# Head pipeline of the mLSTM output-gate phase moved one weight block earlier, with the last head's z blocks adapted, across the scalar, vector and tensor engine programs

A Trainium2 kernel in raw Bass, reviewed for correctness before it was run.

## The reference

~~~python
import jax, jax.numpy as jnp
from jax import lax
import numpy as np
D_MODEL = 2048
BATCH = 1
SEQ = 512
DEPTH = 2
N_META = 16
N_MIXERS = 2
EPS = 1e-6
A_INNER = 2 * D_MODEL
A_HEADS = 8
A_HEAD_IN = A_INNER // A_HEADS
A_DV = A_HEAD_IN
A_DQK = A_HEAD_IN // 2
A_CONV = 4
A_CHUNK = 64
B_HEAD_DIM = 128
B_HEADS = D_MODEL // B_HEAD_DIM
B_INNER = B_HEADS * B_HEAD_DIM
B_QBLOCK = 128
N_A = (DEPTH + 1) // 2
N_B = DEPTH // 2
kernel_name = 'hybrid_mlstm_fox_meta'
def _rmsnorm(x, g):
    xf = x.astype(jnp.float32)
    y = xf * lax.rsqrt(jnp.mean(xf * xf, axis=-1, keepdims=True) + EPS)
    return (y * g.astype(jnp.float32)).astype(x.dtype)
def _causal_conv(x, w, b):
    y = lax.conv_general_dilated(x, w[:, None, :].astype(x.dtype), window_strides=(1,),
                                 padding=[(A_CONV - 1, 0)],
                                 dimension_numbers=('NWC', 'WIO', 'NWC'),
                                 feature_group_count=x.shape[-1])
    return y + b.astype(x.dtype)
def _mlstm_chunk(carry, inp):
    C, n, m = carry
    q, k, v, ig, lf = inp
    L = q.shape[-2]
    b = jnp.cumsum(lf, axis=-1)
    causal = jnp.tril(jnp.ones((L, L), dtype=bool))
    dmat = jnp.where(causal, b[..., :, None] - b[..., None, :] + ig[..., None, :], -jnp.inf)
    m_state = b + m[..., None]
    m_t = jnp.maximum(m_state, jnp.max(dmat, axis=-1))
    s_state = jnp.exp(m_state - m_t)
    w = jnp.exp(dmat - m_t[..., None]) * jnp.einsum('bhtd,bhsd->bhts', q, k)
    num = s_state[..., None] * jnp.einsum('bhtd,bhde->bhte', q, C) + jnp.einsum('bhts,bhse->bhte', w, v)
    den = s_state * jnp.einsum('bhtd,bhd->bht', q, n) + jnp.sum(w, axis=-1)
    h = num / jnp.maximum(jnp.abs(den), jnp.exp(-m_t))[..., None]
    g_end = b[..., -1]
    decay = g_end[..., None] - b + ig
    m_new = jnp.maximum(g_end + m, jnp.max(decay, axis=-1))
    s_old = jnp.exp(g_end + m - m_new)
    w_end = jnp.exp(decay - m_new[..., None])
    C_new = s_old[..., None, None] * C + jnp.einsum('bhs,bhsd,bhse->bhde', w_end, k, v)
    n_new = s_old[..., None] * n + jnp.einsum('bhs,bhsd->bhd', w_end, k)
    return (C_new, n_new, m_new), h
def _mlstm_mixer(xn, w_in, conv_w, conv_b, w_q, w_k, w_v, w_gate, b_gate, head_norm, skip, w_out):
    Bsz, T, _ = xn.shape
    proj = xn @ w_in
    x_m, o_pre, z = jnp.split(proj, 3, axis=-1)
    x_c = jax.nn.silu(_causal_conv(x_m, conv_w, conv_b))
    xc_h = x_c.reshape(Bsz, T, A_HEADS, A_HEAD_IN)
    xm_h = x_m.reshape(Bsz, T, A_HEADS, A_HEAD_IN)
    q = jnp.einsum('bthe,hed->bhtd', xc_h, w_q)
    k = jnp.einsum('bthe,hed->bhtd', xc_h, w_k)
    v = jnp.einsum('bthe,hed->bhtd', xm_h, w_v)
    nqk = A_HEADS * A_DQK
    gw_q = w_gate[:nqk].reshape(A_HEADS, A_DQK, 2 * A_HEADS)
    gw_k = w_gate[nqk:2 * nqk].reshape(A_HEADS, A_DQK, 2 * A_HEADS)
    gw_v = w_gate[2 * nqk:].reshape(A_HEADS, A_DV, 2 * A_HEADS)
    gates = (jnp.einsum('bhtd,hdg->btg', q, gw_q) + jnp.einsum('bhtd,hdg->btg', k, gw_k)
             + jnp.einsum('bhtd,hdg->btg', v, gw_v) + b_gate).astype(jnp.float32)
    ig = jnp.transpose(gates[..., :A_HEADS], (0, 2, 1))
    lf = jnp.transpose(jax.nn.log_sigmoid(gates[..., A_HEADS:]), (0, 2, 1))
    qf = q.astype(jnp.float32) * (A_DQK ** -0.5)
    kf = k.astype(jnp.float32)
    vf = v.astype(jnp.float32)
    carry0 = (jnp.zeros((Bsz, A_HEADS, A_DQK, A_DV), jnp.float32),
              jnp.zeros((Bsz, A_HEADS, A_DQK), jnp.float32),
              jnp.zeros((Bsz, A_HEADS), jnp.float32))
    carry, h_meta = _mlstm_chunk(carry0, (qf[:, :, :N_META], kf[:, :, :N_META], vf[:, :, :N_META],
                                          ig[:, :, :N_META], lf[:, :, :N_META]))
    nc = (T - N_META) // A_CHUNK
    def to_chunks(a):
        r = a[:, :, N_META:]
        r = r.reshape(a.shape[0], a.shape[1], nc, A_CHUNK, *a.shape[3:])
        return jnp.moveaxis(r, 2, 0)
    xs = (to_chunks(qf), to_chunks(kf), to_chunks(vf), to_chunks(ig), to_chunks(lf))
    _, h_real = lax.scan(_mlstm_chunk, carry, xs)
    h_real = jnp.moveaxis(h_real, 0, 2).reshape(Bsz, A_HEADS, T - N_META, A_DV)
    h = jnp.concatenate([h_meta, h_real], axis=2)
    h = jnp.transpose(h, (0, 2, 1, 3)) * jax.nn.sigmoid(o_pre.astype(jnp.float32)).reshape(Bsz, T, A_HEADS, A_DV)
    h = h * lax.rsqrt(jnp.mean(h * h, axis=-1, keepdims=True) + EPS)
    h = h.reshape(Bsz, T, A_INNER) * head_norm.astype(jnp.float32)
    y = (h + skip.astype(jnp.float32) * x_c.astype(jnp.float32)) * jax.nn.silu(z.astype(jnp.float32))
    return y.astype(xn.dtype) @ w_out
def _fox_block(qb, cq, qpos, k, v, ck, kpos):
    s = jnp.einsum('bhqd,bhkd->bhqk', qb, k).astype(jnp.float32) * (B_HEAD_DIM ** -0.5)
    s = s + (cq[..., :, None] - ck[..., None, :])
    s = jnp.where(kpos[None, :] <= qpos[:, None], s, -jnp.inf)
    p = jax.nn.softmax(s, axis=-1)
    return jnp.einsum('bhqk,bhkd->bhqd', p.astype(v.dtype), v)
def _fox_mixer(xn, w_in, b_f, q_norm, k_norm, w_out):
    Bsz, T, _ = xn.shape
    proj = xn @ w_in
    q, k, v, f_pre, z = jnp.split(proj, [B_INNER, 2 * B_INNER, 3 * B_INNER, 3 * B_INNER + B_HEADS], axis=-1)
    def heads(a):
        return jnp.transpose(a.reshape(Bsz, T, B_HEADS, B_HEAD_DIM), (0, 2, 1, 3))
    q = _rmsnorm(heads(q), q_norm)
    k = _rmsnorm(heads(k), k_norm)
    v = heads(v)
    logf = jnp.transpose(jax.nn.log_sigmoid((f_pre + b_f).astype(jnp.float32)), (0, 2, 1))
    c = jnp.cumsum(logf, axis=-1)
    kpos = jnp.arange(T)
    meta_pos = jnp.arange(N_META)
    o_meta = _fox_block(q[:, :, :N_META], c[:, :, :N_META], meta_pos,
                        k[:, :, :N_META], v[:, :, :N_META], c[:, :, :N_META], meta_pos)
    nb = (T - N_META) // B_QBLOCK
    q_r = jnp.moveaxis(q[:, :, N_META:].reshape(Bsz, B_HEADS, nb, B_QBLOCK, B_HEAD_DIM), 2, 0)
    c_r = jnp.moveaxis(c[:, :, N_META:].reshape(Bsz, B_HEADS, nb, B_QBLOCK), 2, 0)
    pos_r = (N_META + jnp.arange(T - N_META)).reshape(nb, B_QBLOCK)
    o_r = lax.map(lambda blk: _fox_block(blk[0], blk[1], blk[2], k, v, c, kpos), (q_r, c_r, pos_r))
    o_r = jnp.moveaxis(o_r, 0, 2).reshape(Bsz, B_HEADS, T - N_META, B_HEAD_DIM)
    o = jnp.concatenate([o_meta, o_r], axis=2)
    o = jnp.transpose(o, (0, 2, 1, 3)).reshape(Bsz, T, B_INNER)
    y = o.astype(jnp.float32) * jax.nn.silu(z.astype(jnp.float32))
    return y.astype(xn.dtype) @ w_out
def setup_inputs(seed: int = 0) -> dict:
    key = jax.random.key(seed)
    ks = jax.random.split(key, 24)
    nrm = jax.random.normal
    f32 = jnp.float32
    x = nrm(ks[0], (BATCH, SEQ, D_MODEL), f32)
    meta_tokens = nrm(ks[1], (N_META, D_MODEL), f32)
    a_norm = 1.0 + 0.02 * nrm(ks[2], (N_A, D_MODEL), f32)
    a_w_in = nrm(ks[3], (N_A, D_MODEL, 3 * A_INNER), f32) * D_MODEL ** -0.5
    a_conv_w = nrm(ks[4], (N_A, A_CONV, A_INNER), f32) * A_CONV ** -0.5
    a_conv_b = 0.02 * nrm(ks[5], (N_A, A_INNER), f32)
    a_w_q = nrm(ks[6], (N_A, A_HEADS, A_HEAD_IN, A_DQK), f32) * A_HEAD_IN ** -0.5
    a_w_k = nrm(ks[7], (N_A, A_HEADS, A_HEAD_IN, A_DQK), f32) * A_HEAD_IN ** -0.5
    a_w_v = nrm(ks[8], (N_A, A_HEADS, A_HEAD_IN, A_DV), f32) * A_HEAD_IN ** -0.5
    gate_in = 2 * A_HEADS * A_DQK + A_HEADS * A_DV
    a_w_gate = nrm(ks[9], (N_A, gate_in, 2 * A_HEADS), f32) * gate_in ** -0.5
    b_in = 0.1 * nrm(ks[10], (N_A, A_HEADS), f32)
    b_fg = jnp.linspace(3.0, 6.0, A_HEADS, dtype=f32)[None, :] + 0.1 * nrm(ks[11], (N_A, A_HEADS), f32)
    a_b_gate = jnp.concatenate([b_in, b_fg], axis=-1)
    a_head_norm = 1.0 + 0.02 * nrm(ks[12], (N_A, A_INNER), f32)
    a_skip = 1.0 + 0.02 * nrm(ks[13], (N_A, A_INNER), f32)
    a_w_out = nrm(ks[14], (N_A, A_INNER, D_MODEL), f32) * A_INNER ** -0.5
    b_norm = 1.0 + 0.02 * nrm(ks[15], (N_B, D_MODEL), f32)
    b_w_in = nrm(ks[16], (N_B, D_MODEL, 4 * B_INNER + B_HEADS), f32) * D_MODEL ** -0.5
    b_b_f = 3.0 + 0.5 * nrm(ks[17], (N_B, B_HEADS), f32)
    b_q_norm = 1.0 + 0.02 * nrm(ks[18], (N_B, B_HEAD_DIM), f32)
    b_k_norm = 1.0 + 0.02 * nrm(ks[19], (N_B, B_HEAD_DIM), f32)
    b_w_out = nrm(ks[20], (N_B, B_INNER, D_MODEL), f32) * B_INNER ** -0.5
    final_norm = 1.0 + 0.02 * nrm(ks[21], (D_MODEL,), f32)
    return {'x': x, 'meta_tokens': meta_tokens,
            'a_norm': a_norm, 'a_w_in': a_w_in, 'a_conv_w': a_conv_w, 'a_conv_b': a_conv_b,
            'a_w_q': a_w_q, 'a_w_k': a_w_k, 'a_w_v': a_w_v, 'a_w_gate': a_w_gate, 'a_b_gate': a_b_gate,
            'a_head_norm': a_head_norm, 'a_skip': a_skip, 'a_w_out': a_w_out,
            'b_norm': b_norm, 'b_w_in': b_w_in, 'b_b_f': b_b_f, 'b_q_norm': b_q_norm,
            'b_k_norm': b_k_norm, 'b_w_out': b_w_out, 'final_norm': final_norm}
def reference(x, meta_tokens, a_norm, a_w_in, a_conv_w, a_conv_b, a_w_q, a_w_k, a_w_v, a_w_gate,
              a_b_gate, a_head_norm, a_skip, a_w_out, b_norm, b_w_in, b_b_f, b_q_norm, b_k_norm,
              b_w_out, final_norm):
    Bsz = x.shape[0]
    meta = jnp.broadcast_to(meta_tokens[None].astype(x.dtype), (Bsz, N_META, D_MODEL))
    h = jnp.concatenate([meta, x], axis=1)
    for i in range(DEPTH):
        j = i // N_MIXERS
        if i % N_MIXERS == 0:
            h = h + _mlstm_mixer(_rmsnorm(h, a_norm[j]), a_w_in[j], a_conv_w[j], a_conv_b[j],
                                 a_w_q[j], a_w_k[j], a_w_v[j], a_w_gate[j], a_b_gate[j],
                                 a_head_norm[j], a_skip[j], a_w_out[j])
        else:
            h = h + _fox_mixer(_rmsnorm(h, b_norm[j]), b_w_in[j], b_b_f[j], b_q_norm[j],
                               b_k_norm[j], b_w_out[j])
    return _rmsnorm(h, final_norm)[:, N_META:]
_drawn_inputs = setup_inputs
def setup_inputs(seed=0):
    import zlib
    import numpy as np
    out = dict(_drawn_inputs(seed))
    spreads = {}
    factors = {'a_conv_b': 3.274,
     'a_head_norm': 5.773,
     'a_skip': 8.0,
     'b_norm': 8.0,
     'b_q_norm': 8.0,
     'b_k_norm': 8.0,
     'final_norm': 2.764}
    for name, (base, spread) in spreads.items():
        noise = np.random.default_rng([zlib.crc32(name.encode()), seed]).standard_normal(out[name].shape)
        drawn = base * np.exp(spread * noise) if base else spread * noise
        out[name] = __import__('jax').numpy.asarray(drawn.astype(out[name].dtype))
    for name, factor in factors.items():
        out[name] = (out[name] * factor).astype(out[name].dtype)
    return out
~~~

## The kernel before

This version passed the check below.

Parts that the change does not touch are left out, as marked.

~~~python
from contextlib import ExitStack
import concourse.bass as bass
from concourse import mybir
F32 = mybir.dt.float32
F32R = mybir.dt.float32r
ALU = mybir.AluOpType
ACT = mybir.ActivationFunctionType
AX_X = mybir.AxisListType.X
ds = bass.ds
P = 128
BANK = 512
def hybrid_trunk(nc, xt, xq, slots, weights, gate_weights, params, a_b_gate, b_b_f, sizes, out):
    SEQ, META, D, AI, AH, DV, DQK, NG, BH, BD, TAPS = sizes
    T = META + SEQ
    HT = T // 2
    HS = SEQ // 2
    KT = D // P
    CT = DV // P
    QT = DQK // P
    M0, M1, M2 = (slice(32 * i, 32 * i + META) for i in range(3))
    MROWS = 64 + META
    W_AFTER = 5
    X_PARTS = 4
    HK = KT // 2
    SLOT = HK * P
    PRODUCTS = 7
    EPS = 1e-6
    S_TILES = [(0, META)] + [(META + P * i, P) for i in range(SEQ // P)]
    NS = len(S_TILES)
    NT = SEQ // P
    E_OFF = [sum(T - s for s, _ in S_TILES[:j]) for j in range(NS + 1)]
    assert (T, KT, CT, QT, BD, NG) == (528, 16, 4, 2, P, 2 * AH) and AI == AH * DV
    A2_0 = 2 * AH
    Z_LAST = A2_0 + AH * CT
# ... lines 35 to 38 left out
    BLOCKS = B2_0 + KT
    PAIRS = (AH - 1) * CT
    PRODUCTS_ALL = HK + PRODUCTS * PAIRS
    def prod(n, i):
        return n * PRODUCTS + (HK + i)
    FIRST_LOADS = [HK // 4] * 4
# ... lines 45 to 47 left out
    FT = AI // P
    C_CW, C_CB = 0, TAPS * FT
    C_HN, C_SK = C_CB + FT, C_CB + 2 * FT
    C_AN = C_SK + FT
    C_BN = C_AN + KT
    C_FN = C_BN + KT
    C_QN, C_KN = C_FN + KT, C_FN + KT + 1
    NPAR = C_KN + 1
    with ExitStack() as ctx:
        def sb(name, shape, dt=F32, scope=ctx):
            return scope.enter_context(nc.sbuf_tensor(name, shape, dt))
# ... lines 59 to 63 left out
        def sem(name):
            return ctx.enter_context(nc.semaphore(name))
        def dram(name, shape):
            return nc.dram_tensor(name, shape, F32).ap()
# ... lines 68 to 73 left out
        x21_d = nc.dram_tensor("x21_scratch", [P, 2 * HK * HT], F32R).ap()
# ... lines 75 to 79 left out
        XH = sb("xh", [P, KT, T], F32R, sx)
        XL = sb("xl", [P, KT, T], F32R, sx)
# ... lines 82 to 90 left out
        QUARTERS = ((A11, A12), (A21, A22))
# ... lines 92 to 126 left out
        OPERANDS = (A11, S1, S2, A12, S3, S4, A22)
# ... lines 128 to 165 left out
        Y = sb("y", [P, BH, SEQ], scope=s4)
        QR = sb("q_raw", [P, SEQ], scope=s4)
        KR = sb("k_raw", [P, T], scope=s4)
        VT = sb("v_t", [P, T], scope=s4)
# ... lines 170 to 173 left out
        SS = [rtmp, sb("scores1", [P, T], scope=s4)]
        PR = sb("probs", [P, NT, T], scope=s4)
        PTh, PTl = (sb(f"probs_t_{n}", [P, 4 * NT - 3, P], F32R, s4) for n in ("high", "low"))
        PM = sb("probs_t_meta", [MROWS, SEQ], F32R, s4)
# ... lines 178 to 192 left out
        mm = [ctx.enter_context(nc.psum_tensor(f"mm{i}", [P, 2 * BANK], F32)) for i in range(2)]
        ax = [ctx.enter_context(nc.psum_tensor(f"ax{i}", [P, 2 * BANK], F32)) for i in range(2)]
        def halves(ps, n=HT, rows=P):
            return ps[0:rows, :].rearrange("p (a n) -> p a n", a=2)[:, :, 0:n]
        def two(ap):
            return ap.rearrange("p (a n) -> p a n", a=2)
        PT_ORDER = (0, 1, 2, NT, 3)
# ... lines 200 to 207 left out
        SCORES_AT = ((ax[0], 0), (ax[1], 0), (ax[1], BANK), (ax[0], 0), (ax[0], BANK))
# ... lines 209 to 355 left out
        def _(pool):
# ... lines 357 to 452 left out
            def load_tile(h, c, gate=True):
                at = ds(h * (CT * T) + c * T, T)
                pool.dma_start(xcb[c % 2][:, :], xc_d[:, at]).then_inc(xc_loaded[c % 2], 16)
                if gate:
                    pool.dma_start(zgb[c % 2][:, :], zg_d[:, at]).then_inc(zg_loaded[c % 2], 16)
            def sum_squares_a2(h):
                for c in range(1, CT):
# ... lines 460 to 462 left out
                    pool.tensor_tensor(rtmp[:, :], sq[0][:, :] if c == 1 else rtmp[:, :], sq[c % 2][:, :],
                                       ALU.add).then_inc(ss2_ready, 1)
            def tiles_y(h, hp, last=False):
                for c in range(CT):
                    pool.wait_ge(y_ready, h * CT + (c + 1))
                    if c < 2:
                        load_tile(h, c + 2, not last)
                    elif not last:
                        load_tile(h + 1, c - 2, not (isinstance(h, int) and h == AH - 2))
                    pool.dma_start(y_d[:, ds(h * (CT * T) + c * T, T)], OTs[hp][:, c, :]).then_inc(y_stored[c % 2], 16)
            def sum_squares(r, w):
                pool.memset(rtmp[:, 0:w], 0.0).then_inc(ss_ready, 2)
# ... lines 475 to 484 left out
            pool.wait_ge(grow, 9)
            pool.dma_start(negm_d, gr["negm"][:, :]).then_inc(grow_stored, 16)
            pool.wait_ge(grow_stored, 16)
            load_negm(0)
            pool.wait_ge(gexp, 3)
            pool.dma_start(floor_d, gr["floor"][:, :]).then_inc(grow_stored, 16)
            pool.wait_ge(grow_stored, 32)
            load_floor(0)
            for c in range(2):
                load_tile(0, c)
            def head_a2(h, hp):
                first = isinstance(h, int) and h == 0
                if not first:
# ... lines 498 to 542 left out
        def _(act):
            def round_w(b, par_):
                if isinstance(b, int) and b >= BLOCKS:
                    return
# ... lines 547 to 551 left out
                if not (isinstance(b, int) and b < 2):
                    act.wait_ge(blk_done, b - 1)
                act.activation(w_hi[par_][:, :], w_raw[par_][:, :], ACT.Copy).then_inc(w_hi_ready, 1)
            def inv_sqrt(src, dst, scale, tmp, n, view, ln, done):
                act.activation(view(tmp), src, ACT.Ln, bias=eps_t[:, 0:1], scale=scale).then_inc(ln, 1)
                act.wait_ge(ln, n)
                act.activation(dst, tmp, ACT.Exp, scale=-0.5).then_inc(done, 1)
            act.dma_start(par[:, :], params).then_inc(par_loaded, 16)
            act.dma_start(bf[:, :], b_b_f.rearrange("a g -> g a")).then_inc(par_loaded, 16)
# ... lines 561 to 582 left out
            for j in range(KT):
                act.wait_ge(x_loaded[j // 2 * X_PARTS // HK], 16)
                if j >= 2:
                    act.wait_ge(sum0_ready, j - 1)
                act.activation(two(sq[j % 2][:, :]), x0[:, j % 2 * 2:j % 2 * 2 + 2, j // 2, :], ACT.Square).then_inc(sq0_ready, 1)
            for s in range(2):
                round_first(s)
# ... lines 590 to 608 left out
            for j, ps in enumerate((mm[0], mm[1], ax[0], ax[1])):
                act.activation(two(pad[j][:, TAPS - 1:]), halves(ps), ACT.Copy).then_inc(ev_first, 1)
            def job_ready(n, p):
                if isinstance(n, int) and n < 0:
# ... lines 613 to 618 left out
            def affine_tile(n, x, p, c):
                job_ready(n, p)
                wait(act, tile_done[p], n + 2)
                act.activation(conv[p][:, :], pad[c + p][:, TAPS - 1:], ACT.Identity,
                               bias=par[:, ds(x * 2 + (C_CB + p), 1)],
                               scale=par[:, ds(x * 2 + (C_CW + (TAPS - 1) * FT + p), 1)]).then_inc(affine, 1)
            def tanh_tile(n, x, p, c):
                wait(act, res_stored[p], n * 16 + 32)
# ... lines 627 to 629 left out
                else:
                    job_ready(n, p)
                    src = pad[c + p][:, TAPS - 1:]
                act.activation(res[p][:, :], src, ACT.Tanh, scale=0.5).then_inc(th_ready, 1)
            def pair(n, c, half):
                more = not (isinstance(n, int) and n == PAIRS - 1)
# ... lines 636 to 664 left out
            def high_xc(h):
                act.wait_ge(xcr_loaded, h * 16 + 16)
                act.activation(flat(xch[:, :, :]), flat(xcr[:, :, :]), ACT.Copy, scale=0.5).then_inc(xmc_hi, 1)
            for n in range(4):
                pair(n, n, n // 2)
# ... lines 670 to 674 left out
            NJ = 2 * QT + CT
# ... lines 676 to 678 left out
            def head_a1(h):
                first = isinstance(h, int) and h == 0
                for j in range(NJ):
# ... lines 682 to 684 left out
                    if not first and j == 2 * QT:
                        act.wait_ge(v_tr, h * NS)
                    act.activation(two(qkv[:, j, :]), halves(ax[j % 2]), ACT.Copy).then_inc(qkv_ev, 1)
                    if not (first and j < 2):
                        act.wait_ge(gate_mm, h * NJ + (j - 1))
                    act.activation(two(gh[j % 2][:, :]), halves(ax[j % 2]), ACT.Copy).then_inc(qkv_hi, 1)
                    if j == 0:
                        act.wait_ge(wg_loaded, h * 16 + 16)
# ... lines 693 to 717 left out
            def gates():
                act.wait_ge(grow, 3)
                act.activation(gr["e"][:, :], gr["abs"][:, :], ACT.Exp, scale=-1.0).then_inc(gexp, 1)
                act.wait_ge(gexp, 1)
                act.activation(gr["e"][:, :], gr["e"][:, :], ACT.Ln, bias=1.0).then_inc(gexp, 1)
                act.wait_ge(grow, 10)
                act.activation(gr["floor"][:, :], gr["m"][:, :], ACT.Exp, scale=-1.0).then_inc(gexp, 1)
            def round_qk(h):
                act.wait_ge(qk_loaded, h * 16 + 16)
# ... lines 727 to 737 left out
            def round_w2(h, j):
                n = S_TILES[j][1]
                cols = slice(E_OFF[j], E_OFF[j + 1])
                act.wait_ge(w_ready, h * NS + (j + 1))
                act.activation(EWh[0:n, cols], EW[0:n, cols], ACT.Copy).then_inc(w2_hi, 1)
                if j == 0:
                    act.activation(EWh[M2, cols], EW[M0, cols], ACT.Copy).then_inc(w2_hi, 1)
            def o_gate(h, hp, c, ps, block_next=True):
                b = h * CT + A2_0
                act.wait_ge(blk_done, b + (c + 1))
                if not (isinstance(h, int) and h < 2):
                    act.wait_ge(y_stored[c % 2], h * 32 - 32)
                act.activation(two(OTs[hp][:, c, :]), halves(ps), ACT.Tanh, scale=0.5).then_inc(ot_ready, 1)
                if block_next:
                    round_w(b + (c + 2), c % 2)
            def squares(h, hp):
                for c in range(CT):
                    act.wait_ge(g_ready, h * CT + (c + 1))
                    if c >= 2:
                        act.wait_ge(ss2_ready, h * (CT - 1) + (c - 1))
                    act.activation(sq[c % 2][:, :], OTs[hp][:, c, :], ACT.Square).then_inc(sqg_ready, 1)
            def inv_norm(h):
                act.wait_ge(sumg_done, h + 1)
                wait(act, y_ready, h * CT)
                inv_sqrt(halves(ax[0]), rstd[:, :], 0.25 / DV, rtmp[:, :], h + 2, two, ln_ready, rstd_ready)
            def head_a2(h, hp):
                squares(h - 1, 1 - hp)
                round_qk(h)
                exponentials(h)
                o_gate(h, hp, 0, mm[0])
                inv_norm(h - 1)
                round_v(h)
                o_gate(h, hp, 1, mm[1])
                for j in range(3):
                    round_w2(h, j)
                o_gate(h, hp, 2, mm[0])
                for j in range(3, NS):
                    round_w2(h, j)
                o_gate(h, hp, 3, mm[1])
            act.wait_ge(v_tr, AH * NS)
            act.wait_ge(qk_stored, AH * 16)
            act.wait_ge(gate_mm, AH * NJ)
            o_gate(0, 0, 0, ax[0], False)
            round_w(A2_0 + 2, 0)
            o_gate(0, 0, 1, ax[1], False)
            round_w(A2_0 + 3, 1)
            round_qk(0)
            gates()
            o_gate(0, 0, 2, ax[0])
            act.activation(vh[0:MROWS, 0, :], rstd[0:MROWS, 0:DV], ACT.Copy, scale=0.0).then_inc(zeroed, 1)
            act.wait_ge(zeroed, 1)
            round_v(0)
            exponentials(0)
            act.activation(EWh[0:MROWS, 0:T], rstd[0:MROWS, :], ACT.Copy, scale=0.0).then_inc(zeroed, 1)
            act.wait_ge(zeroed, 2)
            for j in range(3):
                round_w2(0, j)
            o_gate(0, 0, 3, mm[0])
            for j in range(3, NS):
                round_w2(0, j)
            with act.Fori(0, (AH - 2) // 2) as i:
                for k in range(2):
                    head_a2(i * 2 + (k + 1), (k + 1) % 2)
            head_a2(AH - 1, (AH - 1) % 2)
            squares(AH - 1, (AH - 1) % 2)
            for c in range(CT):
                b = Z_LAST + c
                if c == 0:
                    round_w(b + 2, 0)
                    inv_norm(AH - 1)
                act.wait_ge(blk_done, b + 1)
                act.wait_ge(y_ready, (AH - 1) * CT + max(c - 1, 0))
                act.activation(two(zgb[c % 2][:, :]), halves(mm[c % 2]), ACT.Tanh, scale=0.5).then_inc(th2_ready, 1)
                if 0 < c < CT - 1:
                    round_w(b + 2, c % 2)
            def round_x(src, n=T, weights=None):
                for j in range(KT):
                    if j == W_AFTER and weights is not None:
                        round_w(weights, weights % 2)
                    act.activation(XH[:, j, 0:n], src[:, j, :], ACT.Copy).then_inc(xh_ready, 1)
            def tile_a3(f, i, k, weights=True):
                if weights:
                    round_w(i * 2 + (A3_0 + f * KT + 2 + k), k)
                if f:
                    act.wait_ge(h_acc, i * 2 + (KT + k + 1))
                    act.wait_ge(ss_ready, i * 2 + (k + 1))
                    row = hT3[:, ds(i * 2 + k, 1), :].rearrange("p a n -> p (a n)")
                    act.activation(sq[k][:, :], row, ACT.Square).then_inc(sq_ready, 1)
            for f in range(2):
                act.wait_ge(y_loaded, 16 * (f + 1))
                act.wait_ge(blk_done, A3_0 + f * KT)
                round_x(y_in, T, A3_0 + f * KT + 1)
                with act.Fori(0, KT // 2 - 1) as i:
                    for k in range(2):
                        tile_a3(f, i, k)
                for k in range(2):
                    tile_a3(f, KT // 2 - 1, k, k == 0)
            act.wait_ge(sumsq_done, 2)
            inv_sqrt(halves(ax[0]), rstd[:, :], 1.0 / D, rtmp[:, :], AH + 2, two, ln_ready, rstd_ready)
            for j in range(KT):
                if j == W_AFTER:
                    round_w(B1_0 + 1, (B1_0 + 1) % 2)
                act.wait_ge(xt_ready, KT + j + 1)
                act.activation(XH[:, j, :], xt3[j % 2][:, :], ACT.Copy).then_inc(xh_ready, 1)
            act.wait_ge(f_row, 2)
            act.activation(fg["e"][:, :], fg["abs"][:, :], ACT.Exp, scale=-1.0).then_inc(fexp, 1)
            act.wait_ge(fexp, 1)
            act.activation(fg["l1"][:, :], fg["e"][:, :], ACT.Ln, bias=1.0).then_inc(fexp, 1)
            round_w(B1_0 + 2, B1_0 % 2)
            act.wait_ge(h_stored2, 16)
            act.activation(Vm[:, :], rstd[0:MROWS, 0:BD], ACT.Copy, scale=0.0).then_inc(zeroed, 1)
            act.activation(PM[:, :], rstd[0:MROWS, 0:SEQ], ACT.Copy, scale=0.0).then_inc(zeroed, 1)
            act.wait_ge(zeroed, 4)
            def softmax_exp(p_, i):
# ... lines 852 to 861 left out
            def head_b1(h, first, attend):
                b = h * B1_PER + (B1_0 + 1)
                q0 = B1_0 + 1
                act.wait_ge(blk_done, b + 1)
                if not first:
                    act.wait_ge(hat_lo, h * 2)
# ... lines 868 to 870 left out
                if attend:
                    for i in range(3):
                        softmax_exp(h - 1, i)
                act.wait_ge(blk_done, b + 2)
                act.activation(two(KR[:, :]), halves(mm[1]), ACT.Copy).then_inc(qkv4_ev, 1)
                act.activation(two(sq[1][:, :]), halves(mm[1]), ACT.Square).then_inc(sq4_ready, 1)
                round_w(b + 3, (q0 + 1) % 2)
                if attend:
                    softmax_exp(h - 1, 3)
                    high_pt(h - 1, 0)
                act.wait_ge(blk_done, b + 3)
                if not first:
                    act.wait_ge(vtr4, h * 2)
                act.activation(two(VT[:, :]), halves(mm[0]), ACT.Copy).then_inc(qkv4_ev, 1)
                if attend:
                    for n in range(1, NT + 1):
                        high_pt(h - 1, n)
                round_w(b + 4, q0 % 2)
                act.wait_ge(blk_done, b + 4)
                row = Y[:, ds(h, 1), :].rearrange("p a n -> p (a n)")
                act.activation(row, mm[1][:, 0:SEQ], ACT.Tanh, scale=0.5).then_inc(th4_ready, 1)
                act.wait_ge(sum4_done, h * 2 + 1)
                act.activation(two(rtmp[:, :]), halves(mm[0]), ACT.Ln, bias=eps_t[:, 0:1], scale=1.0 / BD).then_inc(ln4_ready, 1)
                act.wait_ge(sum4_done, h * 2 + 2)
                act.activation(rq_ln[:, :], ax[0][:, 0:NT], ACT.Ln, bias=eps_t[:, 0:1], scale=1.0 / BD).then_inc(ln4_ready, 1)
                act.wait_ge(ln4_ready, h * 2 + 2)
                act.activation(rstd[:, :], rtmp[:, :], ACT.Exp, scale=-0.5).then_inc(r4_ready, 1)
                act.activation(rq[:, :], rq_ln[:, :], ACT.Exp, scale=-0.5).then_inc(r4_ready, 1)
                act.wait_ge(vtr4, h * 2 + 2)
                act.activation(Vh[:, :], ax[1][:, 0:NT * BD], ACT.Copy).then_inc(v4_hi, 1)
# ... lines 901 to 913 left out
            act.wait_ge(y4_ready, BH - 1)
            act.wait_ge(blk_done, B2_0)
            round_y(range(0, 5))
            for i in range(3):
# ... lines 918 to 927 left out
            def tile_b2(i, k, more=True):
# ... lines 929 to 934 left out
                if not (isinstance(i, int) and i == 0):
                    act.wait_ge(out_tr, i * 2 + (k - 1))
                act.activation(hg[k][:, :], row, ACT.Copy, scale=par[:, ds(i * 2 + (C_FN + k), 1)]).then_inc(hg_ready, 1)
            for k in range(2):
                tile_b2(0, k)
# ... lines 940 to 944 left out
            act.wait_ge(sumsq_done, 3)
            act.activation(stat5[:, 0, :], ax[0][:, 0:NT], ACT.Ln, bias=eps_t[:, 0:1], scale=1.0 / D).then_inc(stat5_ready, 1)
            act.wait_ge(stat5_ready, 1)
            act.activation(stat5[:, 1, :], stat5[:, 0, :], ACT.Exp, scale=-0.5).then_inc(stat5_ready, 1)
            act.wait_ge(stat5_ready, 2)
            act.wait_ge(out_raw, KT)
            for i in range(1, NT, 2):
                act.activation(o_nat[:, i, :], o_nat[:, i, :], ACT.Copy, scale=stat5[:, 1, i:i + 1]).then_inc(o_odd, 1)
        @block.vector
        def _(dve):
            def low_w(b, par_):
                if isinstance(b, int) and b >= BLOCKS:
                    return
# ... lines 958 to 1136 left out
            NJ = 2 * QT + CT
# ... lines 1138 to 1212 left out
            dve.wait_ge(v_stored, 32 * AH)
            dve.tensor_copy(two(gr["ig"][:, :]), halves(mm[0], HT, AH)).then_inc(grow, 1)
            dve.tensor_copy(two(gr["f"][:, :]), halves(mm[1], HT, AH)).then_inc(grow, 1)
            dve.wait_ge(grow, 2)
            dve.scalar_tensor_tensor(out=gr["abs"][:, :], in0=gr["f"][:, :], scalar=-1.0, in1=gr["f"][:, :],
                                     op0=ALU.mult, op1=ALU.max).then_inc(grow, 1)
            dve.memset(gr["one"][:, :], 1.0).then_inc(grow, 1)
            low_w(A2_0 + 3, 1)
# ... lines 1221 to 1228 left out
            dve.wait_ge(grow, 7)
            dve.tensor_tensor_scan(gr["M"][:, :], gr["one"][:, :], gr["a"][:, :], 0.0, ALU.mult, ALU.max).then_inc(grow, 1)
            dve.wait_ge(grow, 8)
            dve.tensor_scalar(gr["negm"][:, :], gr["M"][:, :], -1.0, None, ALU.mult).then_inc(grow, 1)
# ... lines 1233 to 1255 left out
            def w_rows(h, tiles):
                for j in tiles:
# ... lines 1258 to 1262 left out
                    if j == 0:
                        row, src = two(row), halves(ps, HT, n)
                    dve.scalar_tensor_tensor(out=row, in0=src, scalar=float(DQK) ** -0.5, in1=row,
                                             op0=ALU.mult, op1=ALU.mult).then_inc(w_ready, 1)
                for j in tiles:
# ... lines 1268 to 1270 left out
                    dve.tensor_tensor(EWh[M1, cols] if j == 0 else EWl[0:n, cols], EW[0:n, cols], EWh[0:n, cols].bitcast(F32),
                                      ALU.subtract).then_inc(w2_lo, 1)
            def mix_tile(h, hp, c):
                o = OTs[hp][:, c, :]
                if c == 0:
                    dve.wait_ge(rstd_ready, h + 1)
                dve.scalar_tensor_tensor(out=o, in0=o, scalar=par[:, ds(h * CT + (C_HN + c), 1)], in1=rstd[:, :],
                                         op0=ALU.mult, op1=ALU.mult).then_inc(mix_ready, 1)
                dve.wait_ge(mix_ready, h * (2 * CT) + (2 * c + 1))
                dve.wait_ge(xc_loaded[c % 2], h * 32 + (c // 2 * 16 + 16))
                dve.scalar_tensor_tensor(out=o, in0=xcb[c % 2][:, :], scalar=par[:, ds(h * CT + (C_SK + c), 1)], in1=o,
                                         op0=ALU.mult, op1=ALU.add).then_inc(mix_ready, 1)
            def gate_tile(h, hp, c):
                o = OTs[hp][:, c, :]
                dve.wait_ge(mix_ready, h * (2 * CT) + (2 * c + 2))
                dve.tensor_tensor(o, o, zgb[c % 2][:, :], ALU.mult).then_inc(y_ready, 1)
            def tiles_y(h, hp):
                for c in range(CT):
                    mix_tile(h, hp, c)
                    dve.wait_ge(zg_loaded[c % 2], h * 32 + (c // 2 * 16 + 16))
                    gate_tile(h, hp, c)
            def attend(h, hp):
                b = h * CT + A2_0
                OT = OTs[hp]
                w_rows(h, range(3))
                if not (isinstance(h, int) and h == 0):
                    low_w(b + 3, 1)
                low_v(h)
                w_rows(h, range(3, NS))
                low_w(b + 4, 0)
                dve.wait_ge(floor_loaded, h * 16 + 16)
                dve.wait_ge(pv_done, h * (1 + CT) + 1)
                dve.scalar_tensor_tensor(out=two(dn[:, :]), in0=halves(ax[1]), scalar=-1.0, in1=two(floor_b[:, :]),
                                         op0=ALU.mult, op1=ALU.max).then_inc(dn_ready, 1)
                dve.wait_ge(dn_ready, h * 3 + 1)
                dve.tensor_tensor(two(dn[:, :]), halves(ax[1]), two(dn[:, :]), ALU.max).then_inc(dn_ready, 1)
                dve.wait_ge(dn_ready, h * 3 + 2)
                dve.reciprocal(dn[:, :], dn[:, :]).then_inc(dn_ready, 1)
                dve.wait_ge(dn_ready, h * 3 + 3)
                for c in range(CT):
                    dve.wait_ge(ot_ready, h * CT + (c + 1))
                    dve.scalar_tensor_tensor(out=OT[:, c, :], in0=OT[:, c, :], scalar=1.0, in1=dn[:, :],
                                             op0=ALU.add, op1=ALU.mult).then_inc(og_ready, 1)
                for c in range(CT):
                    dve.wait_ge(pv_done, h * (1 + CT) + (c + 2))
                    dve.wait_ge(og_ready, h * CT + (c + 1))
                    dve.tensor_tensor(two(OT[:, c, :]), halves(ax[c % 2]), two(OT[:, c, :]), ALU.mult).then_inc(g_ready, 1)
                low_w(b + 5, 1)
            def head_a2(h, hp):
                low_qk(h)
                exponents(h)
                causal_w(h)
                low_w(h * CT + (A2_0 + 2), 0)
                tiles_y(h - 1, 1 - hp)
                attend(h, hp)
            exponents(0)
            causal_w(0)
            attend(0, 0)
            with dve.Fori(0, (AH - 2) // 2) as i:
                for k in range(2):
                    head_a2(i * 2 + (k + 1), (k + 1) % 2)
            head_a2(AH - 1, (AH - 1) % 2)
            h, hp = AH - 1, (AH - 1) % 2
            low_w(Z_LAST + 2, 0)
            for c in range(CT):
                mix_tile(h, hp, c)
                dve.wait_ge(th2_ready, c + 1)
                dve.scalar_tensor_tensor(out=two(zgb[c % 2][:, :]), in0=two(zgb[c % 2][:, :]), scalar=1.0,
                                         in1=halves(mm[c % 2]), op0=ALU.add, op1=ALU.mult).then_inc(gate2_ready, 1)
                dve.wait_ge(gate2_ready, c + 1)
                gate_tile(h, hp, c)
                if c < CT - 2:
                    low_w(Z_LAST + c + 3, (c + 1) % 2)
            for f in range(2):
                xl_base = KT * f
                dve.wait_ge(y_loaded, 16 * (f + 1))
                for j in range(KT):
                    if j == W_AFTER:
                        low_w(A3_0 + f * KT + 1, 1)
                    low_x(y_in[:, j, :], j)
                dve.wait_ge(h_loaded, 16)
                def add_a3(i, k, weights=True):
                    b = i * 2 + (A3_0 + f * KT + k)
                    dve.wait_ge(blk_done, b + 1)
                    if f:
                        dve.wait_ge(h_acc, i * 2 + (k + 1))
                    row = hT3[:, ds(i * 2 + k, 1), :].rearrange("p a (b n) -> p (a b) n", b=2)
                    dve.tensor_tensor(row, row, halves(mm[k]), ALU.add).then_inc(h_acc, 1)
                    if weights:
                        low_w(b + 2, k)
                with dve.Fori(0, KT // 2 - 1) as i:
                    for k in range(2):
# ... lines 1363 to 1367 left out
            for j in range(KT + 1):
                if j == W_AFTER + 1:
                    low_w(B1_0 + 1, (B1_0 + 1) % 2)
                if j < KT:
                    norm_tile(hT3[:, j, :], j, par[:, C_BN + j:C_BN + j + 1], xt3)
# ... lines 1373 to 1376 left out
            dve.wait_ge(xl_ready, 3 * KT)
            dve.wait_ge(blk_done, B1_0 + 1)
            dve.tensor_scalar(two(fg["f"][:, :]), halves(mm[1], HT, BH), bf[:, 0:1], None, ALU.add).then_inc(f_row, 1)
            dve.wait_ge(f_row, 1)
            dve.scalar_tensor_tensor(out=fg["abs"][:, :], in0=fg["f"][:, :], scalar=-1.0, in1=fg["f"][:, :],
                                     op0=ALU.mult, op1=ALU.max).then_inc(f_row, 1)
            dve.memset(fg["one"][:, :], 1.0).then_inc(f_row, 1)
            dve.wait_ge(fexp, 2)
# ... lines 1385 to 1494 left out
            def add_b2(i, k, more=True):
                b = i * 2 + (B2_0 + k)
                dve.wait_ge(blk_done, b + 1)
                row = hT5[:, ds(i * 2 + k, 1), META:T].rearrange("p a n -> p (a n)")
                dve.tensor_tensor(row, row, mm[k][:, 0:SEQ], ALU.add).then_inc(h_acc, 1)
# ... lines 1500 to 1522 left out
        def _(pe):
            ALL = ((0, 0, HT), (BANK, HT, HT))
            REAL = ((0, META, SEQ),)
            PACKED = ((0, 0, SEQ),)
# ... lines 1527 to 1532 left out
            def block_tile(par_, ps, spans, k, fresh):
# ... lines 1534 to 1537 left out
                if k == KT - 1:
                    i.then_inc(blk_done, 1)
            BEHIND = 8
            def two_blocks(b, par_, ps, spans, fresh):
# ... lines 1542 to 1556 left out
            def quarters_tile(par_, ps, k):
# ... lines 1558 to 1562 left out
                if k == KT - 1:
                    i.then_inc(blk_done, 1)
            def block_a(b, par_, ps, tiles=range(KT)):
                if tiles[0] == 0:
                    pe.wait_ge(w_lo_ready, b + 1)
# ... lines 1568 to 1586 left out
            BANKS = (mm[0][:, 0:HT], mm[1][:, 0:HT], mm[0][:, BANK:BANK + HT], ax[0][:, 0:HT],
# ... lines 1588 to 1612 left out
            NJ = 2 * QT + CT
# ... lines 1614 to 1701 left out
            def scores_a2(h, j):
                s, n = S_TILES[j]
                ps, at0 = SCORES_AT[j]
                if j == 0:
                    pe.wait_ge(qk_lo, h + 1)
                    if isinstance(h, int) and h == 0:
                        pe.wait_ge(ot_ready, 2)
                    else:
                        pe.wait_ge(rstd_ready, h)
# ... lines 1711 to 1718 left out
            def over_s(ps, meta, high, low):
                for j, (s, n) in enumerate(S_TILES):
                    for a in range(2):
                        lo, hi = max(s, a * HT), (a + 1) * HT
                        if lo >= hi:
                            continue
                        last = not any(max(s2, a * HT) < hi for s2, _ in S_TILES[j + 1:])
                        cols = slice(E_OFF[j] + lo - s, E_OFF[j] + hi - s)
                        if j == 0:
# ... lines 1728 to 1731 left out
                                passes.append((low(j), EWh[:, cols]))
                        for k, (v, w) in enumerate(passes):
                            i = pe.matmul(ps[:, a * BANK + lo - a * HT:a * BANK + HT], v, w,
                                          start=j == 0 and k == 0, stop=last and k == len(passes) - 1)
                i.then_inc(pv_done, 1)
            def den_sum(h):
                pe.wait_ge(w2_lo, h * NS + NS)
                over_s(ax[1], ones_r[0:32 + META, :], lambda j: ones_r[:, :], None)
            def probs_v2(h):
                pe.wait_ge(v_lo, h * 2 + 2)
                for c in range(CT):
                    if c == 1:
                        pe.wait_ge(dn_ready, h * 3 + 2)
                    if c > 1:
                        pe.wait_ge(g_ready, h * CT + (c - 1))
                    cols = slice(c * P, (c + 1) * P)
                    over_s(ax[c % 2], vh[0:MROWS, 0, cols], lambda j: vh[:, j, cols], lambda j: vl[:, j, cols])
            def sum_g(h):
                pe.wait_ge(g_ready, h * CT + CT)
                pe.wait_ge(ss2_ready, h * (CT - 1) + (CT - 1))
                full_sum(ax[0], rtmp, HT).then_inc(sumg_done, 1)
            def head_a2(h):
                b = h * CT + A2_0
                pe.wait_ge(ot_ready, h * CT)
                block_a(b, 0, mm[0])
                sum_g(h - 1)
                block_a(b + 1, 1, mm[1])
                for j in range(3):
                    scores_a2(h, j)
                pe.wait_ge(ot_ready, h * CT + 1)
                block_a(b + 2, 0, mm[0])
                for j in range(3, NS):
                    scores_a2(h, j)
                pe.wait_ge(ot_ready, h * CT + 2)
                block_a(b + 3, 1, mm[1], range(0, 10))
                den_sum(h)
                block_a(b + 3, 1, mm[1], range(10, KT))
                probs_v2(h)
            gates()
            pe.wait_ge(ot_ready, 1)
            block_a(A2_0 + 2, 0, ax[0], range(0, 9))
            a_columns()
            block_a(A2_0 + 2, 0, ax[0], range(9, KT))
            pe.wait_ge(ot_ready, 3)
            for j in range(3):
                scores_a2(0, j)
            pe.wait_ge(grow, 12)
            block_a(A2_0 + 3, 1, mm[0])
            for j in range(3, NS):
                scores_a2(0, j)
            den_sum(0)
            probs_v2(0)
            with pe.Fori(1, AH) as h:
                head_a2(h)
            for c in range(CT):
                pe.wait_ge(*((ot_ready, AH * CT - 1 + c) if c < 2 else (gate2_ready, c - 1)))
                block_a(Z_LAST + c, c % 2, mm[c % 2])
                if c == 0:
                    sum_g(AH - 1)
            def out_blocks(b0, acc0, spans, fresh, mm1_free):
                for k in range(2):
                    if k:
                        pe.wait_ge(*mm1_free)
                    blockmm(b0 + k, (b0 + k) % 2, mm[k], spans, fresh if k == 0 else None)
                with pe.Fori(1, KT // 2) as i:
                    for k in range(2):
                        pe.wait_ge(h_acc, i * 2 + (acc0 + k - 1))
                        blockmm(i * 2 + (b0 + k), (b0 + k) % 2, mm[k], spans)
            pe.wait_ge(gate2_ready, CT - 1)
            out_blocks(A3_0, 0, ALL, 0, (gate2_ready, CT))
            pe.wait_ge(h_acc, KT - 1)
            out_blocks(A3_0 + KT, KT, ALL, KT, (h_acc, KT))
            pe.wait_ge(ss_ready, KT + 2)
            full_sum(ax[0], rtmp, HT).then_inc(sumsq_done, 1)
            pe.wait_ge(h_acc, 2 * KT)
            two_blocks(B1_0, B1_0 % 2, (mm[1], mm[0]), (ALL, REAL), 2 * KT)
            def scores(p_, i):
                w = S_TILES[i + 1][0] + P
                q, ql = Qh[:, i * P:(i + 1) * P], Ql[:, i * P:(i + 1) * P]
                if i < 3:
                    at = (ax[0][:, 0:w], ax[0][:, BANK:BANK + w], ax[1][:, 0:w])[i]
                    m = three_f32r(at, q, ql, Kh[:, 0:w], Kl[:, 0:w], True, True)
# ... lines 1814 to 1997 left out
def kernel(**inputs):
# ... lines 1999 to 2005 left out
    for name, a in packed.items():
        arrays[f"in_{name}_dram"] = a
        args.append(nc.dram_tensor(f"in_{name}_dram", a.shape, _mybir.dt.from_np(a.dtype), kind="ExternalInput").ap())
    args.append(sizes)
    shape = tuple(inputs["x"].shape)
    args.append(nc.dram_tensor("out_0_dram", shape, _mybir.dt.from_np(_np.dtype("float32")), kind="ExternalOutput").ap())
# ... lines 2012 to 2015 left out
~~~

## The change

The change runs the first gate block of head h+1 on the tensor engine during head h, around the denominator sum, so the array has work while the other engines finish the weights. The scalar engine then applies that block's tanh at the end of head h. All later gate blocks, weight roundings and low parts move up one place, and in the last head the first z block takes the vacated slot. Head 0 is arranged to enter this steady state with its fourth block in `mm[1]`.

~~~diff
--- before.py
+++ after.py
@@ -759,22 +759,32 @@
             def inv_norm(h):
                 act.wait_ge(sumg_done, h + 1)
                 wait(act, y_ready, h * CT)
                 inv_sqrt(halves(ax[0]), rstd[:, :], 0.25 / DV, rtmp[:, :], h + 2, two, ln_ready, rstd_ready)
+            def z_tanh(c):
+                b = Z_LAST + c
+                act.wait_ge(blk_done, b + 1)
+                act.wait_ge(y_ready, (AH - 1) * CT + max(c - 1, 0))
+                act.activation(two(zgb[c % 2][:, :]), halves(mm[c % 2]), ACT.Tanh, scale=0.5).then_inc(th2_ready, 1)
+                if c < CT - 1:
+                    round_w(b + 2, c % 2)
             def head_a2(h, hp):
                 squares(h - 1, 1 - hp)
                 round_qk(h)
                 exponentials(h)
-                o_gate(h, hp, 0, mm[0])
+                o_gate(h, hp, 1, mm[1])
                 inv_norm(h - 1)
                 round_v(h)
-                o_gate(h, hp, 1, mm[1])
+                o_gate(h, hp, 2, mm[0])
                 for j in range(3):
                     round_w2(h, j)
-                o_gate(h, hp, 2, mm[0])
+                o_gate(h, hp, 3, mm[1])
                 for j in range(3, NS):
                     round_w2(h, j)
-                o_gate(h, hp, 3, mm[1])
+                if isinstance(h, int) and h == AH - 1:
+                    z_tanh(0)
+                else:
+                    o_gate(h + 1, 1 - hp, 0, mm[0])
             act.wait_ge(v_tr, AH * NS)
             act.wait_ge(qk_stored, AH * 16)
             act.wait_ge(gate_mm, AH * NJ)
             o_gate(0, 0, 0, ax[0], False)
@@ -791,26 +801,21 @@
             act.activation(EWh[0:MROWS, 0:T], rstd[0:MROWS, :], ACT.Copy, scale=0.0).then_inc(zeroed, 1)
             act.wait_ge(zeroed, 2)
             for j in range(3):
                 round_w2(0, j)
-            o_gate(0, 0, 3, mm[0])
+            o_gate(0, 0, 3, mm[1])
             for j in range(3, NS):
                 round_w2(0, j)
+            act.wait_ge(grow_stored, 32)
+            o_gate(1, 1, 0, mm[0])
             with act.Fori(0, (AH - 2) // 2) as i:
                 for k in range(2):
                     head_a2(i * 2 + (k + 1), (k + 1) % 2)
             head_a2(AH - 1, (AH - 1) % 2)
             squares(AH - 1, (AH - 1) % 2)
-            for c in range(CT):
-                b = Z_LAST + c
-                if c == 0:
-                    round_w(b + 2, 0)
-                    inv_norm(AH - 1)
-                act.wait_ge(blk_done, b + 1)
-                act.wait_ge(y_ready, (AH - 1) * CT + max(c - 1, 0))
-                act.activation(two(zgb[c % 2][:, :]), halves(mm[c % 2]), ACT.Tanh, scale=0.5).then_inc(th2_ready, 1)
-                if 0 < c < CT - 1:
-                    round_w(b + 2, c % 2)
+            inv_norm(AH - 1)
+            for c in range(1, CT):
+                z_tanh(c)
             def round_x(src, n=T, weights=None):
                 for j in range(KT):
                     if j == W_AFTER and weights is not None:
                         round_w(weights, weights % 2)
@@ -1292,13 +1297,12 @@
             def attend(h, hp):
                 b = h * CT + A2_0
                 OT = OTs[hp]
                 w_rows(h, range(3))
-                if not (isinstance(h, int) and h == 0):
-                    low_w(b + 3, 1)
+                low_w(b + 4, 0)
                 low_v(h)
                 w_rows(h, range(3, NS))
-                low_w(b + 4, 0)
+                low_w(b + 5, 1)
                 dve.wait_ge(floor_loaded, h * 16 + 16)
                 dve.wait_ge(pv_done, h * (1 + CT) + 1)
                 dve.scalar_tensor_tensor(out=two(dn[:, :]), in0=halves(ax[1]), scalar=-1.0, in1=two(floor_b[:, :]),
                                          op0=ALU.mult, op1=ALU.max).then_inc(dn_ready, 1)
@@ -1314,14 +1318,14 @@
                 for c in range(CT):
                     dve.wait_ge(pv_done, h * (1 + CT) + (c + 2))
                     dve.wait_ge(og_ready, h * CT + (c + 1))
                     dve.tensor_tensor(two(OT[:, c, :]), halves(ax[c % 2]), two(OT[:, c, :]), ALU.mult).then_inc(g_ready, 1)
-                low_w(b + 5, 1)
+                low_w(b + 6, 0)
             def head_a2(h, hp):
                 low_qk(h)
                 exponents(h)
                 causal_w(h)
-                low_w(h * CT + (A2_0 + 2), 0)
+                low_w(h * CT + (A2_0 + 3), 1)
                 tiles_y(h - 1, 1 - hp)
                 attend(h, hp)
             exponents(0)
             causal_w(0)
@@ -1330,9 +1334,8 @@
                 for k in range(2):
                     head_a2(i * 2 + (k + 1), (k + 1) % 2)
             head_a2(AH - 1, (AH - 1) % 2)
             h, hp = AH - 1, (AH - 1) % 2
-            low_w(Z_LAST + 2, 0)
             for c in range(CT):
                 mix_tile(h, hp, c)
                 dve.wait_ge(th2_ready, c + 1)
                 dve.scalar_tensor_tensor(out=two(zgb[c % 2][:, :]), in0=two(zgb[c % 2][:, :]), scalar=1.0,
@@ -1752,21 +1755,22 @@
                 full_sum(ax[0], rtmp, HT).then_inc(sumg_done, 1)
             def head_a2(h):
                 b = h * CT + A2_0
                 pe.wait_ge(ot_ready, h * CT)
-                block_a(b, 0, mm[0])
+                block_a(b + 1, 1, mm[1])
                 sum_g(h - 1)
-                block_a(b + 1, 1, mm[1])
+                pe.wait_ge(ot_ready, h * CT + 1)
+                block_a(b + 2, 0, mm[0])
                 for j in range(3):
                     scores_a2(h, j)
-                pe.wait_ge(ot_ready, h * CT + 1)
-                block_a(b + 2, 0, mm[0])
+                pe.wait_ge(ot_ready, h * CT + 2)
+                block_a(b + 3, 1, mm[1])
                 for j in range(3, NS):
                     scores_a2(h, j)
-                pe.wait_ge(ot_ready, h * CT + 2)
-                block_a(b + 3, 1, mm[1], range(0, 10))
+                pe.wait_ge(ot_ready, h * CT + 3)
+                block_a(b + 4, 0, mm[0], range(0, 10))
                 den_sum(h)
-                block_a(b + 3, 1, mm[1], range(10, KT))
+                block_a(b + 4, 0, mm[0], range(10, KT))
                 probs_v2(h)
             gates()
             pe.wait_ge(ot_ready, 1)
             block_a(A2_0 + 2, 0, ax[0], range(0, 9))
@@ -1775,19 +1779,21 @@
             pe.wait_ge(ot_ready, 3)
             for j in range(3):
                 scores_a2(0, j)
             pe.wait_ge(grow, 12)
-            block_a(A2_0 + 3, 1, mm[0])
+            block_a(A2_0 + 3, 1, mm[1])
             for j in range(3, NS):
                 scores_a2(0, j)
+            block_a(A2_0 + 4, 0, mm[0], range(0, 10))
             den_sum(0)
+            block_a(A2_0 + 4, 0, mm[0], range(10, KT))
             probs_v2(0)
             with pe.Fori(1, AH) as h:
                 head_a2(h)
-            for c in range(CT):
-                pe.wait_ge(*((ot_ready, AH * CT - 1 + c) if c < 2 else (gate2_ready, c - 1)))
+            for c in range(1, CT):
+                pe.wait_ge(*((ot_ready, AH * CT) if c < 2 else (gate2_ready, c - 1)))
                 block_a(Z_LAST + c, c % 2, mm[c % 2])
-                if c == 0:
+                if c == 1:
                     sum_g(AH - 1)
             def out_blocks(b0, acc0, spans, fresh, mm1_free):
                 for k in range(2):
                     if k:
~~~

## The check

The check is the build for the chip, then a run in the instruction-level simulator with its race detector on. The run must end, and the outputs must be finite and agree with the reference within bounds. The ways it can end:

A. it passes
B. a data race: two accesses to the same memory (SBUF, PSUM or DRAM) that nothing orders, a PSUM bank conflict among them
C. a semaphore race: a wait that different increments can meet, or an increment or clear that is not ordered with a wait and can change what the wait sees
D. deadlock or hang: instructions wait on each other for ever, whether the build finds the cycle, the simulator stops, or the run times out
E. NaN or inf turns up in an output or on the way
F. wrong values: finite, but they differ from the reference by more than the check allows
G. a read of memory that was never written or still holds another tile's data, or an access out of bounds
H. the build refuses the kernel: no space, an operand or instruction that the hardware rules do not allow, or a check of the builder such as low-precision accumulation
I. the chip stops the program with an error

## The review, before the run

**Order of weight blocks.** Each engine must take blocks in sequence and with the right parity.
- ACT: `o_gate(h, c)` calls `round_w(b + (c + 2), c % 2)`. Head 0 rounds A2_0+4 and +5, and `o_gate(1, 1, 0, mm[0])` rounds +6. Head 1 then rounds +7, +8, +9 and +10. Head 7 rounds Z_LAST-1, Z_LAST and Z_LAST+1, and `z_tanh` 0 to 2 round Z_LAST+2 to +4.
- DVE: `attend(0)` takes +4, +5, +6. Head 1 takes +7 before `tiles_y`, then +8, +9, +10. `attend(7)` ends on Z_LAST+2, so deleting `low_w(Z_LAST + 2, 0)` is right. The tail loop does Z_LAST+3 and +4.
- PE: head 0 does +3 and +4, head h does b+1 to b+4, and the tail does Z_LAST+1 to +3.

No block is skipped or repeated.

**PSUM reuse.** After `o_gate(h, c)`, `ot_ready` is 4h+c+1.
- Block b+1 into `mm[1]` waits for 4h, which is the read of (h-1, 3).
- Block b+2 into `mm[0]` waits for 4h+1, the read of (h, 0).
- Block b+3 waits for 4h+2, and block b+4 for 4h+3.
- Every wait names the last reader of that bank pair.
- In head 0, `mm[0]` and `mm[1]` held the gate rows. DVE copied them at `grow` 1 and 2, and PE waits for `grow` 12.
- The tail waits for `ot_ready` 32 for `mm[1]`, then `gate2_ready` 1 and 2. `z_tanh(0)` and the DVE product both read `mm[0]` before `gate2_ready` 1.

**OTs one head early.** `o_gate(h + 1, 1 - hp, 0, mm[0])` overwrites head h-1's tile 0.
- Its wait evaluates to `y_stored[0]` ≥ 32h, which is both even-tile stores of heads 0 to h-1. Stores of head h cannot count early, because they need `inv_norm(h)`, which comes later on ACT.
- `tiles_y(h - 1)` precedes `attend(h)` on DVE, so this wait closes no cycle.
- For head 1 there is no store wait, but `act.wait_ge(grow_stored, 32)` covers the pool DMAs out of `gr`. The `blk_done` wait comes after PE's `grow` 12 and `w2_lo` 5, so earlier DVE and PE users of any shared bytes are ordered too.

**Deadlock, head h.**
- PE block b+1 needs `low_w(b+1)`, done in `attend(h-1)` after `w_rows`. Block b+2 needs `low_w(b+2)`, at the end of `attend(h-1)`.
- - Block b+3 needs `low_w(b+3)`, which needs `o_gate(h, 1)`, which needs block b+1.
- Block b+4 needs `low_w(b+4)`, which needs `o_gate(h, 2)` and block b+2.
- `den_sum` needs `round_w2` for tiles 3 and 4, which precede `o_gate(h+1, 0)` on ACT.
- The final `low_w(b + 6, 0)` needs block b+4, which PE finishes before `probs_v2`.
- In head 7, `low_w(Z_LAST+2)` needs `z_tanh(0)`, which needs block Z_LAST and `y_ready` 28, both earlier.

**zgb.** `z_tanh(0)` now runs before `squares(7)`. It waits for `y_ready` 28, so head 6's gate tiles have read `zgb`. No head 7 gate load is issued (`h == AH - 2` and `last` suppress it). Tiles 2 and 3 wait for 29 and 30.

**Splitting block b+4 around `den_sum`.** The two use different tensors (`mm[0]` and `ax[1]`), so neither clears the other's accumulation bits. The same split existed before on `mm[1]`.

**Numerics, shapes and loops.** The arithmetic is unchanged. `h + 1` is a plain expression, and `hp` alternates correctly: head 6 uses `hp` 0 and opens `OTs[1]` for head 7.

**Least trusted place.** The weight-loading program is not shown and did not change. If it queued head h+1's v load, waiting on `low_v(h)`, ahead of block b+4, it would now hang, because `low_v(h)` follows `round_w(b+4)`. The old order of releases (`low_w(b+2)`, `low_w(b+3)`, then `low_v(h)`) puts the loads of b+4 and b+5 ahead of that v load, which still works. Memory shared with `OTs[1]` comes second, and the new `grow_stored` wait addresses it.

Chances: A 85%, B 5%, C 1%, D 5%, E 0.5%, F 2%, G 0.5%, H 0.5%, I 0.5%.

Forecast: A

## The result

The version passed the check. It also gave the right result on a Trainium2 chip.

## An earlier try

An earlier version of this change failed with a data race:

~~~text
RaceCondition: Single-core race (core 0)
WRITE(ot1) without proper synchronization with prior op READ(gr_floor) that updates grow_stored to 32, but this WRITE only waited on grow_stored >= 16. The prior op is SDMA packets on SWDGE queue 0 (qPoolDynamic) engines 0,1,2,3,4,5,6,7 (#73 on engine 0).
Prior Instruction I-766 :  PL DMACopy wait:S[gexp]>=3 out=[dt.float32@floor_scratch_set:[[528, 8], [1, 528]]] in=[dt.float32@gr_floor_set:[[528, 8], [1, 528]]] queue=qPoolDynamic mode=Copy oob_is_err=True cce_op=AluOpType.bypass single_packet=False ant_dge_precooked=False  update:S[grow_stored]+=16
Current Instruction I-2145 : ACT Activation wait:S[blk_done]>=21 out=[dt.float32@ot1_set:[[2112, 128], [1, 528]]] in=[dt.float32@mm0_set:[[1024, 128], [512, 2], [1, 264]], 0, 0.5, 0] func=ActivationFunctionType.Tanh  update:S[ot_ready]++1
~~~

From that version to this one:

~~~diff
--- before.py
+++ after.py
@@ -799,18 +799,19 @@
             round_v(0)
             exponentials(0)
             act.activation(EWh[0:MROWS, 0:T], rstd[0:MROWS, :], ACT.Copy, scale=0.0).then_inc(zeroed, 1)
             act.wait_ge(zeroed, 2)
             for j in range(3):
                 round_w2(0, j)
             o_gate(0, 0, 3, mm[1])
             for j in range(3, NS):
                 round_w2(0, j)
+            act.wait_ge(grow_stored, 32)
             o_gate(1, 1, 0, mm[0])
             with act.Fori(0, (AH - 2) // 2) as i:
                 for k in range(2):
                     head_a2(i * 2 + (k + 1), (k + 1) % 2)
             head_a2(AH - 1, (AH - 1) % 2)
             squares(AH - 1, (AH - 1) % 2)
             inv_norm(AH - 1)
             for c in range(1, CT):
                 z_tanh(c)
~~~

## Which parts matter

Each of these was run through the same check:

- the change without its part at lines 803 to 1300 (from `for c in range(CT):`) of the kernel before: failed with a data race ("RaceCondition: Single-core race (core 0) / WRITE(w_hi0) without proper synchronization with prior op READ(w_hi0) which is DVE instruction #1326, but this WRITE is only synchronized with DVE instructions through #1325. / Prior Instruction I-5193 : DVE TensorTensor wait:S[w_hi_ready]>=51 out=[dt.float32r@w_lo0_set:[[2048, 128], [1, 2048]]] in=[dt.float32@w_raw0_set:[[2048, 128], [1, 2048]], dt.float32@w_hi0_set:[[2048, 128], [1, 2048]]] op=AluOpType.subtract  update:S[w_lo_ready]++1")
- the change without its part at lines 1334 to 1768 (from `low_w(Z_LAST + 2, 0)`) of the kernel before: failed with a data race ("RaceCondition: Single-core race (core 0) / READ(w_hi0) without proper synchronization with prior op WRITE(w_hi0) which is Activation instruction #611, but this READ is only synchronized with Activation instructions through #609. / Prior Instruction I-2149 : ACT Activation wait:S[blk_done]>=21 out=[dt.float32r@w_hi0_set:[[2048, 128], [1, 2048]]] in=[dt.float32@w_raw0_set:[[2048, 128], [1, 2048]], 0, 1, 0] func=ActivationFunctionType.Copy  update:S[w_hi_ready]++1")

## Why

The change moves the first gate block of heads 1 to 7 into the head before, and the scalar, vector and tensor engines have to make the same move. With `A2_0` = 2·8 = 16, head 1's first block is 20.

**Output tiles in `OTs[1]`.** The earlier try decides this place. `o_gate(1, 1, 0, mm[0])` waits for `blk_done` 21 and then writes `ot1`. The tool reported this write against the pool's store of `gr["floor"]`, so the two tensors share bytes. The write inherited only `grow_stored >= 16`, while the store brings the count to 32.

In the kernel before, the same write came after `squares(0)`. That waits for `g_ready`, which DVE reaches only past `dve.wait_ge(floor_loaded, h * 16 + 16)`. The pool calls `load_floor(0)` only after `pool.wait_ge(grow_stored, 32)`. That `load_floor` raises `floor_loaded` is inferred, since its body is left out.

Moving the gate ahead of `squares(0)` lost this chain. Block 20 on PE depends on `grow` 12 and, through `den_sum(0)`, on `w2_lo` 5, but not on the floor store. `act.wait_ge(grow_stored, 32)` replaces the chain. Two stores raise `grow_stored`, so 32 means both are complete. The passing run shows that the wait does not hang; ACT's `gates()`, which feeds `gexp` 3, comes earlier in ACT's program.

**Later reuse of the output tiles.** `o_gate(h + 1, 1 - hp, 0, mm[0])` waits for `y_stored[0]` ≥ 32h, which is both even-tile stores of heads 0 to h-1. Stores of head h cannot fill the count early, because they need `inv_norm(h)`, later on ACT. This matters because the Trainium skill ("DMA: Bandwidth & Descriptors") says that partial completions of a later DMA can satisfy a shared count.

**Weight buffers.** The two runs with a part left out show that the engines' shifts belong together.
- The first kept the old ACT tail and the first two old `low_w` calls inside `attend`. `z_tanh(0)` then rounds `Z_LAST + 2` = 50 into `w_hi0`, and the old tail rounds it again. The tool named a DVE read waiting for `w_hi_ready>=51`, which fits block 50. The text does not print the writer; the second rounding fits.
- The second kept the old PE `head_a2` and the extra `low_w(Z_LAST + 2, 0)`. PE then begins head 1 with block 20 again. Meanwhile ACT rounds block 22 into `w_hi0` after `blk_done` 21, which is the printed prior write. The reader is not printed; PE's repeated block 20 fits.

**PSUM.** Blocks b+1 to b+4 wait for `ot_ready` 4h, 4h+1, 4h+2 and 4h+3. Each value is the last ACT read of the `mm` buffer about to be written. For b+4 the weight chain gives the same order: `low_w(b + 4)` needs the rounding that `o_gate(h, 2)` issues after its tanh. In head 0, `pe.wait_ge(grow, 12)` stands before the first weight block of this phase into `mm[0]` or `mm[1]`, past DVE's copies of the gate rows.

**The last head.** `z_tanh(0)` waits for `y_ready` 28, so head 6 has finished with `zgb`. It takes the place of a gate for a head 8 that does not exist. PE's tail therefore starts at c = 1, behind `ot_ready` 32.

**Not settled.** The bodies of `low_w` and the weight loader are left out. No run removed a single PSUM or `y_stored` wait. What the earlier try would have computed is unknown, because the race was reported. Whether the change saves time is not shown.

## On a chip

This version also gave the right result on a Trainium2 chip, but the report shows neither the number of runs nor the timing. The Trainium skill ("PSUM — Partial Sum Buffer") says that two engines in one PSUM bank and quadrant at once raise an error or return wrong data. On the chip, avoiding that rests on waits such as the code's `ot_ready`, `g_ready` and `gate2_ready` holding under real timing.

## The review in hindsight

The forecast was right. The deciding step was under "OTs one head early": "For head 1 there is no store wait, but `act.wait_ge(grow_stored, 32)` covers the pool DMAs out of `gr`." The earlier try failed exactly where that line was missing. The block count for each engine was also sound: the two runs with a part left out broke that sequence and raced on `w_hi0`.

Two points could have been better. The review did not say why the wait had become necessary. The old order had come through `squares(0)`, `floor_loaded` and the pool's `grow_stored` wait, readable in the printed code but for the body of `load_floor`, and the earlier position of the gate removed that path.

It also placed memory shared with `OTs[1]` second to the unseen weight loader. The shared memory was where an earlier try did fail. The sentence that "earlier DVE and PE users of any shared bytes are ordered too" was broad for an allocation that is left out. It was not contradicted.

## What to carry to other kernels

When an instruction moves earlier in its engine's program, list the waits it used to stand behind and ask which orderings it inherited from them, including those for tensors that share its bytes under another name. Where a DMA reads the old bytes, a wait for its full completion count orders the new write after it; here the count of 16 on `grow_stored` did not. When a software pipeline shifts by one block, write out the block numbers for every engine from prologue to tail: with parts of two engines left at the old position, each of the two runs here raced on the shared weight buffer.
